# A change to a kernel

A Trainium2 kernel in raw Bass. Each change is traced through the code before it is run; then its result is given, and at the end why.

## The inputs

From the reference program:

~~~python
D_MODEL = 1024
BATCH = 1
SEQ = 256
DEPTH = 1
LRU_WIDTH = 1024
LRU_BLOCKS = 16
LRU_BLOCK_W = LRU_WIDTH // LRU_BLOCKS
CONV_WIDTH = 4
LRU_C = 8.0
HEAD_DIM = 64
N_Q_HEADS = 16
N_KV_HEADS = 4
Q_PER_KV = N_Q_HEADS // N_KV_HEADS
ATTN_WIDTH = N_Q_HEADS * HEAD_DIM
KV_WIDTH = N_KV_HEADS * HEAD_DIM
WINDOW = 128
BLOCK = 128
ROPE_THETA = 10000.0
D_FF = 2816
MACARON_SCALE = 0.5
NORM_EPS = 1e-6
MASK_VALUE = -1e30
IN_WIDTH = 2 * LRU_WIDTH + ATTN_WIDTH + 2 * KV_WIDTH + 2 * D_MODEL
IN_SPLITS = (
    LRU_WIDTH,
    2 * LRU_WIDTH,
    2 * LRU_WIDTH + ATTN_WIDTH,
    2 * LRU_WIDTH + ATTN_WIDTH + KV_WIDTH,
    2 * LRU_WIDTH + ATTN_WIDTH + 2 * KV_WIDTH,
    2 * LRU_WIDTH + ATTN_WIDTH + 2 * KV_WIDTH + D_MODEL,
)
DEPTH_2 = 2
CONV_WIDTH_2 = 512
CONV_GROUPS = 8
CONV_K = 3
MLA_HEADS = 8
MLA_Q_LORA = 256
MLA_KV_LORA = 128
MLA_NOPE = 64
MLA_ROPE = 32
MLA_V = 64
MLA_QK = MLA_NOPE + MLA_ROPE
DIL_PATTERNS = ((128, 1), (512, 4), (2048, 16))
DIL_HEADS = 8
def setup_inputs(seed=0):
    out = dict(first_inputs(seed))
    for name, value in second_inputs(seed + 1).items():
        if name != "x":
            out[name + "_2"] = value
    return out
def setup_inputs(seed=0):
    import zlib
    import numpy as np
    out = dict(_drawn_inputs(seed))
    spreads = {}
    factors = {'lru_b_a': 8.0,
     'lru_b_x': 8.0,
     'attn_sinks': 2.697,
     'ffn2_post_g': 3.133,
     'norm_g_2': 4.304,
     'b_gate_2': 4.319,
     'conv_b_2': 25.754,
     'q_a_norm_g_2': 8.0,
     'kv_a_norm_g_2': 8.0,
     'mla_q_norm_g_2': 8.0,
     'mla_k_norm_g_2': 8.0,
     'dil_q_norm_g_2': 30.447,
     'dil_k_norm_g_2': 30.14}
    for name, (base, spread) in spreads.items():
        noise = np.random.default_rng([zlib.crc32(name.encode()), seed]).standard_normal(out[name].shape)
        drawn = base * np.exp(spread * noise) if base else spread * noise
        out[name] = jnp.asarray(drawn.astype(out[name].dtype))
    for name, factor in factors.items():
        out[name] = (out[name] * factor).astype(out[name].dtype)
    return out
~~~

## The kernel

This version passes the check below. Parts that the changes do not touch are left out, as marked.

~~~python
import math
from contextlib import ExitStack
import concourse.bass as bass
import numpy as np
from concourse import mybir
F32 = mybir.dt.float32
F32R = mybir.dt.float32r
ALU = mybir.AluOpType
ACT = mybir.ActivationFunctionType
AX = mybir.AxisListType
P = 128
SEQ = 256
TOK = SEQ // P
D = 1024
KD = D // P
D_FF = 2816
FF_STEP = 256
FF_STEPS = D_FF // FF_STEP
# ... lines 19 to 23 left out
ROW = 2048
# ... lines 25 to 27 left out
HEAD = 64
HALF = HEAD // 2
Q_HEADS = 16
# ... lines 31 to 33 left out
MLA_HEADS = 8
NOPE = 64
ROPE2 = 32
QK = NOPE + ROPE2
# ... lines 38 to 47 left out
FFN_TILES = 6 * FF_STEPS
MIX_CHUNKS = 17
MIX_TILES = 4 * MIX_CHUNKS
FFN1_AT = 0
MIX_AT = FFN1_AT + FFN_TILES
FFN2_AT = MIX_AT + MIX_TILES
# ... lines 54 to 59 left out
def slot_windows():
# ... lines 61 to 67 left out
    for layer in range(LAYERS):
        at, after = layer_at(layer), layer_at(layer + 1)
# ... lines 70 to 72 left out
def plan_slots():
# ... lines 74 to 76 left out
    for t in range(ALL_TILES):
        free = [(max(after, taken.get(s, 0)), s) for s, first, end, after in wins if first <= t < end]
        at, s = min(free)
        slot_of.append(s)
        free_at.append(at)
        taken[s] = t + 1
    return slot_of, free_at
# ... lines 84 to 90 stand in the diff
C_ROPE2 = C_ROPE1 + 2 * TOK * HALF
N_CONST = C_ROPE2 + 2 * TOK * (ROPE2 // 2)
# ... lines 93 to 97 left out
L_GCOL = L_GK + ROPE2
N_LP = L_GCOL + 2
GATE_CHUNKS = 6
def At(base, layer=0, per=0):
    return base + layer * per
class Steps:
    def __init__(self, eng, sem):
        self.eng, self.sem, self.n = eng, sem, 0
# ... lines 106 to 130 left out
def block_program(nc, x, weights, consts, params1, gains, lru_w, layer_params, gate_bias, out):
    ctx = ExitStack()
    with ctx:
        def sb(name, shape, dt=F32, align=32):
            return ctx.enter_context(nc.sbuf_tensor(name, shape, dt, align_bytes=align))
        def sem(name):
            return ctx.enter_context(nc.semaphore(name))
# ... lines 138 to 140 left out
        x_hi = sb("x_hi", [P, KD, SEQ], F32R, ROW)
        x_lo = sb("x_lo", [P, KD, SEQ], F32R, ROW)
# ... lines 143 to 146 left out
        res = sb("res", [P, TOK, D])
        norm = sb("norm", [P, TOK, D])
        cst = sb("cst", [P, N_CONST])
# ... lines 150 to 156 left out
        sum_recip = sb("sum_recip", [P, TOK * Q_HEADS])
# ... lines 158 to 163 stand in the diff
        rope1 = cst[:, C_ROPE1:C_ROPE1 + 2 * TOK * HALF].rearrange("p (c t i) -> p c t i", c=2, t=TOK)
        rope2 = cst[:, C_ROPE2:N_CONST].rearrange("p (c t i) -> p c t i", c=2, t=TOK)
# ... lines 166 to 171 left out
        def view(at, *shape):
            n = int(np.prod(shape))
            assert at + n <= ARENA, (at, shape)
            flat = arena[:, at:at + n]
            if len(shape) == 1:
                return flat
            names = "abcd"[:len(shape)]
            return flat.rearrange(f"p ({' '.join(names)}) -> p {' '.join(names)}",
                                  **{n_: s for n_, s in zip(names[:-1], shape[:-1])})
# ... lines 181 to 191 left out
        gate_t = view(5888, 2, TOK, D)
# ... lines 193 to 200 left out
        gelu = norm[:, :, :].rearrange("p t (f s) -> p (t f) s", s=SEQ)
# ... lines 202 to 218 left out
        a_z = view(17664, 4, SEQ)
# ... lines 220 to 226 stand in the diff
                return w_hi[:, s, :], w_lo[:, s, :]
# ... lines 228 to 231 left out
        psum = ctx.enter_context(nc.psum_tensor("psum", [P, 8, 512], F32))
        def gate_bank(i, tok):
# ... lines 234 to 239 stand in the diff
            return psum[:, 2 * (fill % 2):2 * (fill % 2) + 2, :]
# ... lines 241 to 246 left out
        def wide(b, n):
            return psum[:, b:8, :].rearrange("p b n -> p (b n)")[:, 0:n]
        raw_loaded = [sem(f"raw_loaded{i}") for i in range(RAW)]
        pre_loaded = [sem(f"pre_loaded{i}") for i in range(5)]
        gate_done = sem("gate_done")
        pre_scaled = sem("pre_scaled")
# ... lines 253 to 259 stand in the diff
        gain_loaded = sem("gain_loaded")
        layer_loaded = sem("layer_loaded")
        bias_loaded = sem("bias_loaded")
        x_ready = sem("x_ready")
# ... lines 264 to 272 left out
        norm_turned = sem("norm_turned")
        norm_hi = sem("norm_hi")
        norm_lo = sem("norm_lo")
# ... lines 276 to 283 left out
        act_freed = sem("act_freed")
# ... lines 285 to 326 left out
        merged_hi = sem("merged_hi")
        merged_lo = sem("merged_lo")
# ... lines 329 to 366 left out
            return base + (4 * chunk if chunk < 3 else 4 * chunk + 3)
# ... lines 368 to 381 stand in the diff
            for h in range(2):
                part = slice(512 * h, 512 * (h + 1))
                sp.wait_ge(x_ready, done + 2 + h)
                sp.dma_start(out[P:2 * P, part], res[:, 1, part]).then_inc(x_stored, 16)
            sp.wait_ge(x_stored, 16 * 3)
        @block.gpsimd
        def _(pool):
# ... lines 389 to 391 left out
            def inverse_root(at, n, width, done, factor=1.0):
# ... lines 393 to 398 left out
                pool.tensor_tensor(rstd[:, at:at + n], mean[:, 0:n], power[:, 0:n], ALU.pow).then_inc(done, 1)
# ... lines 400 to 433 left out
        def _(act):
            step = Steps(act, act_step)
            next_tile = 0
            def split_hi(t):
# ... lines 438 to 440 left out
                act.activation(slot(t)[0], raw[:, t % RAW, :], ACT.Copy).then_inc(hi_ready, 1)
            def refill(done, most=2):
                nonlocal next_tile
                for _ in range(most):
                    if next_tile < ALL_TILES and FREE_AT[next_tile] <= done:
                        split_hi(next_tile)
# ... lines 447 to 453 stand in the diff
                act.activation(junk, res[:, tok, :], ACT.Square,
                               accum_out=squares[:, tok:tok + 1]).then_inc(squares_ready, 1)
            def post_square(n, tok, last):
                if tok == 0:
                    act.wait_ge(first_rows_done, n + 1)
                else:
                    act.wait_ge(weights_used, last)
                act.activation(norm[:, tok, :], wide(4 + 2 * tok, D), ACT.Square,
                               accum_out=squares[:, 2 + tok:3 + tok]).then_inc(post_squares, 1)
            def x_copy(n, tok):
                for b in range(2):
                    act.wait_ge(norm_turned, 4 * n + 2 * tok + b + 1)
# ... lines 466 to 473 stand in the diff
                                   src[:, 512 * b:512 * (b + 1)], ACT.Copy, scale=scale).then_inc(done, 1)
            def load_gain(n):
                act.dma_start(gain_row, gains[n, :, :]).then_inc(gain_loaded, 16)
            def load_layer(l):
                act.dma_start(lp, layer_params[l, :, :]).then_inc(layer_loaded, 16)
            def swish(f, i, tok, base):
                if tok == 0:
                    act.wait_ge(gate_done, FF_STEPS * f + i + 1)
                else:
                    act.wait_ge(weights_used, gate_tile(base, i) + 4)
                n = 2 * (FF_STEPS * f + i) + tok
                if i:
                    act.wait_ge(half_swish, n - 1)
                else:
                    act.wait_ge(scale_ready, 2 * (TOK * f + tok) + 1)
                act.activation(ff_t[:, tok, :], psum[:, gate_bank(i, tok), 0:FF_STEP], ACT.Tanh,
                               scale=ff_scale[:, tok:tok + 1]).then_inc(swish_tanh, 1)
# ... lines 491 to 496 left out
            def block1_scales():
# ... lines 498 to 500 left out
                act.activation(soft[:, 1, :], soft[:, 0, :], ACT.Exp, scale=-1.0).then_inc(abs_exp, 1)
            def ffn(f, base):
# ... lines 503 to 515 left out
                swish_first = f == 1
                if swish_first:
                    swish(f, 1, 0, base)
# ... lines 519 to 528 stand in the diff
                for i in range(2, FF_STEPS - 1):
# ... lines 530 to 537 left out
                        refill(g + 5)
# ... lines 539 to 545 stand in the diff
                    if f == 0 and i == 7:
# ... lines 547 to 550 left out
                swish(f, i, 0, base)
# ... lines 552 to 559 stand in the diff
                refill(g + 2, 1)
                swish(f, i, 1, base)
# ... lines 562 to 577 left out
            def probs_copy(u):
                act.wait_ge(probs_turned, u)
# ... lines 580 to 594 stand in the diff
            act.dma_start(lru_blocks.rearrange("p a f d -> p (a f d)"), lru_w).then_inc(lru_loaded, 16)
# ... lines 596 to 598 left out
            act.activation(kv_tok, pair(F_KV), ACT.Copy).then_inc(act_freed, 1)
# ... lines 600 to 608 left out
            def lru_half(half):
                fs = slice(4 * half, 4 * half + 4)
                act.wait_ge(lru_ready, half + 1)
                act.activation(y1_hi[:, fs, :], gelu[:, fs, :], ACT.Copy, scale=0.5).then_inc(lru_hi, 1)
            def tanh_part(half, which):
# ... lines 614 to 620 left out
                ins.then_inc(act_freed, 1)
# ... lines 622 to 632 left out
            for c in range(2, MIX_CHUNKS - 2):
                t = At(MIX_AT + 4 * c)
                u = c - 6
                if c == 5:
                    act.wait_ge(qk_turned, 1)
                    act.activation(q_t[:, 0:4, :].rearrange("p a s -> p (a s)"), wide(4, 1024), ACT.Copy,
# ... lines 639 to 644 stand in the diff
                if c in (2, 3):
                    h = c - 2
                    act.activation(q_tok[:, :, h * 512:(h + 1) * 512], pair(F_Q0 + h), ACT.Copy).then_inc(act_freed, 1)
                if c in (4, 5):
                    h = c - 4
                    act.activation(xb[:, 4 * h:4 * h + 4, CONV1 - 1:XB_W],
                                   pair(F_XB0 + h).rearrange("p b (f s) -> p (b f) s", s=SEQ), ACT.Copy
                                   ).then_inc(act_freed, 1)
                    act.wait_ge(edge_cleared, 1)
                    act.wait_ge(*freed(F_XB0 + h))
                    for f in range(4 * h, 4 * h + 4):
                        ins = act.activation(xc[:, f, :], xb[:, f, 0:SEQ], ACT.Identity,
# ... lines 657 to 666 stand in the diff
                    tanh_part(0, 1)
                    act.wait_ge(*freed(F_GATE1))
                    act.activation(lru_e.rearrange("p f s -> p (f s)"), gelu.rearrange("p f s -> p (f s)"), ACT.Square
                                   ).then_inc(gelu_squared, 1)
                if 8 <= c <= 11:
                    j = c - 8
                    act.activation(gate_t[:, j // 2, :, (j % 2) * 512:(j % 2 + 1) * 512],
                                   pair((F_GL0, F_GL1, F_GA0, F_GA1)[j]), ACT.Tanh, scale=0.5).then_inc(act_freed, 1)
                if c == 5:
                    act.wait_ge(qk_turned, 2)
                    act.activation(k_t.rearrange("p a s -> p (a s)"), psum[:, 4, :], ACT.Copy).then_inc(k_copied, 1)
                if c == 8:
# ... lines 679 to 681 left out
                    act.activation(lru_e.rearrange("p f s -> p (f s)"), lru_e.rearrange("p f s -> p (f s)"),
                                   ACT.Tanh, scale=GELU_C * GELU_A).then_inc(gelu_tanh, 1)
# ... lines 684 to 738 left out
            for l in range(LAYERS):
# ... lines 740 to 748 left out
                rows_dil = [[(j * 512, (j + 1) * 512, qt * DIL_HEADS + h) for j, h in enumerate(heads)]
# ... lines 750 to 762 stand in the diff
                    act.activation(probs[:, :].rearrange("p (t n) -> p t n", t=TOK), z, ACT.Square
                                   ).then_inc(dil_squares, 1)
# ... lines 765 to 773 left out
                for c in range(1, LAYER_CHUNKS + 2):
# ... lines 775 to 782 left out
                    if c == 3:
# ... lines 784 to 788 left out
                        act.activation(mla_v.rearrange("p t (h n) -> p (t h) n", n=HEAD), up[:, :, NOPE:P],
                                       ACT.Copy).then_inc(up_copied, 1)
                    if c != 3 and c < LAYER_CHUNKS + 1:
                        chunk_done(t)
                    if c == 1:
# ... lines 794 to 800 left out
                        act.activation(z[:, :, 0:416], pair(0)[:, :, 0:416], ACT.Copy).then_inc(act_freed, 1)
# ... lines 802 to 810 stand in the diff
                        z = norm[:, c - 11, :].rearrange("p (t n) -> p t n", t=TOK)
                        act.activation(z, pair(fill_of(c - 1)), ACT.Tanh, scale=0.5).then_inc(silu_tanh, 1)
                    if c == 13:
                        act.wait_ge(values_ready, At(UB + 3, l, UNITS_LAYER))
                        act.activation(a_c, pair(fill_of(c - 1)).rearrange("p b (f s) -> p (b f) s", s=SEQ), ACT.Copy
                                       ).then_inc(act_freed, 1)
                    if c == 16:
                        act.activation(a_z, pair(fill_of(c - 1)).rearrange("p b (f s) -> p (b f) s", s=SEQ), ACT.Tanh,
                                       scale=0.5).then_inc(silu_tanh, 1)
# ... lines 820 to 822 left out
                    if 17 <= c <= 22:
# ... lines 824 to 826 left out
                        act.activation(pre, pre, ACT.Tanh, scale=0.5).then_inc(gate_squashed, 1)
# ... lines 828 to 841 left out
                    if c == 8:
                        for r in range(2):
                            act.wait_ge(mla_turned, At(r + 1, l, 4))
                            act.activation(mla_t[0:QK, 4 * r:4 * r + 4, :].rearrange("p h s -> p (h s)"),
                                           wide((6, 4)[r % 2], 1024)[0:QK, :], ACT.Copy,
                                           scale=lp[0:QK, L_GCOL + r // 2:L_GCOL + r // 2 + 1]
# ... lines 848 to 852 left out
                    if c == 8:
                        for r in range(2, 4):
                            act.wait_ge(mla_turned, At(r + 1, l, 4))
                            act.activation(mla_t[0:QK, 4 * r:4 * r + 4, :].rearrange("p h s -> p (h s)"),
                                           wide((6, 4)[r % 2], 1024)[0:QK, :], ACT.Copy,
# ... lines 858 to 866 stand in the diff
                        for tok in range(TOK):
                            act.activation(qk[:, tok, 0:MLA_HEADS, :].rearrange("p h n -> p (h n)"),
                                           wide(2 * ((3 + tok) % 2), MLA_HEADS * QK), ACT.Copy).then_inc(act_freed, 1)
# ... lines 870 to 873 left out
                    if c == 17:
                        act.wait_ge(ya_ready, At(1, l, 1))
                        act.activation(y1_hi[:, 0:4, :], a_z, ACT.Copy, scale=0.5).then_inc(ya_hi, 1)
# ... lines 877 to 902 left out
        def _(dve):
# ... lines 904 to 909 left out
            def refill(done, most=2):
                nonlocal next_tile
                for _ in range(most):
                    if next_tile < ALL_TILES and FREE_AT[next_tile] <= done:
                        split_lo(next_tile)
                        next_tile += 1
            def rest(out_, in_, scale, hi):
                return dve.scalar_tensor_tensor(out_, in_, scale, hi.bitcast(F32), ALU.mult, ALU.subtract)
            def bank_rests(lo, hi, f0, src, scale, copied, n, done):
                for b in range(2):
                    fs = slice(f0 + 2 * b, f0 + 2 * b + 2)
                    dve.wait_ge(copied, (n + (b + 1)))
                    rest(lo[:, fs, :].rearrange("p f s -> p (f s)"), src[:, 512 * b:512 * (b + 1)], scale,
                         hi[:, fs, :].rearrange("p f s -> p (f s)")).then_inc(done, 1)
# ... lines 924 to 927 left out
            def post_add(n, tok):
                dve.wait_ge(post_rstd, TOK * n + tok + 1)
                dve.scalar_tensor_tensor(res[:, tok, :], norm[:, tok, :], rstd[:, 2 + tok:3 + tok],
# ... lines 931 to 941 stand in the diff
                dve.scalar_tensor_tensor(norm[:, tok, :], res[:, tok, :], rstd[:, tok:tok + 1], pre_rows[n],
                                         ALU.mult, ALU.mult).then_inc(pre_scaled, 1)
# ... lines 944 to 952 stand in the diff
                dve.tensor_scalar(ff_scale[:, tok:tok + 1], root, 0.5, None, ALU.mult).then_inc(scale_ready, 1)
                dve.scalar_tensor_tensor(ff_scale[:, TOK + tok:TOK + tok + 1], root, 0.5, root, ALU.mult, ALU.mult
                                         ).then_inc(scale_ready, 1)
# ... lines 956 to 969 left out
            def hidden_rest(f, i, toks):
# ... lines 971 to 973 left out
                dve.tensor_tensor(y1_lo[:, h:h + 2, cols],
                                  psum[:, 2, :].rearrange("p (a s) -> p a s", s=SEQ)[:, :, cols],
# ... lines 976 to 982 stand in the diff
                    swish_scales(1, 1)
# ... lines 984 to 994 left out
# ... lines 995 to 1007 stand in the diff
# ... lines 1008 to 1021 left out
# ... lines 1022 to 1030 stand in the diff
                swiglu(f, i, (1,))
                refill(g + 2, 1)
                x_rest(2 * f + 1, 0)
# ... lines 1034 to 1074 left out
            def block1_constants(part):
# ... lines 1076 to 1088 left out
                if part == 1:
                    step.link(dve.tensor_tensor(poly, poly, t_, ALU.mult))
                    step.link(dve.tensor_scalar(t_, par[:, B_LAM:B_LAM + KD], -1.0, 0.0, ALU.mult, ALU.max))
# ... lines 1092 to 1104 stand in the diff
            for q in range(1, 4):
                refill(MIX_AT + q)
            temps = [probs[:, 0:512], probs[:, 512:], probs_t[:, 0:512], probs_t[:, 512:]]
# ... lines 1108 to 1272 left out
            x_rest(2, 0)
            refill(t + 4, 1)
# ... lines 1275 to 1284 stand in the diff
                base = At(LAYER_AT, l, LAYER_TILES)
# ... lines 1286 to 1295 left out
                def dil_sum(j):
                    dve.wait_ge(dil_squares, At(j + 1, l, 6))
                    at = 8 + 16 * (j % 2)
                    dve.tensor_reduce(squares[:, at:at + 16], probs[:, :].rearrange("p (h n) -> p h n", n=HEAD), AX.X,
                                      ALU.add).then_inc(dil_sums, 1)
                def dil_norm(j):
                    at = 8 + 16 * (j % 2)
# ... lines 1303 to 1309 left out
                def conv2(taps):
                    for tap in taps:
                        for f in range(4):
                            w = L_CONVW + 4 * tap + f
                            if tap == 0:
                                ins = dve.tensor_scalar(a_y[:, f, :], conv_in[:, f, 0:SEQ], lp[:, w:w + 1],
                                                        lp[:, L_CONVB + f:L_CONVB + f + 1], ALU.mult, ALU.add)
                            else:
                                ins = dve.scalar_tensor_tensor(a_y[:, f, :], conv_in[:, f, tap:tap + SEQ],
                                                               lp[:, w:w + 1], a_y[:, f, :], ALU.mult, ALU.add)
                            step.mark(ins)
                        step.sync()
# ... lines 1322 to 1354 left out
                for c in range(1, LAYER_CHUNKS + 2):
# ... lines 1356 to 1364 left out
                    if c == 14:
                        dve.wait_ge(weights_used, t)
                        dve.wait_ge(*freed(fill_of(12), l))
                        step.link(dve.tensor_tensor(conv_in[:, :, CONV2 - 1:], a_c,
                                                    pair(fill_of(13)).rearrange("p b (f s) -> p (b f) s", s=SEQ),
# ... lines 1370 to 1376 stand in the diff
                                                    ALU.mult))
# ... lines 1378 to 1470 left out
                    if c == 6:
                        for n, at in enumerate((L_GQ, L_GK)):
                            part = qk[:, :, n * MLA_HEADS:(n + 1) * MLA_HEADS, NOPE:]
# ... lines 1474 to 1486 left out
                        gate_heads(1, (0, 0, P, 1), gate_of(0)).then_inc(values_read, 1)
# ... lines 1488 to 1494 stand in the diff
                        rest(y1_lo[:, 0:4, :], a_z, 0.5, y1_hi[:, 0:4, :]).then_inc(ya_lo, 1)
# ... lines 1496 to 1498 left out
                refill(t, 1)
# ... lines 1500 to 1507 stand in the diff
                refill(t + 4)
                bank_rests(x_lo, x_hi, 4, second_half(fill_of(LAYER_CHUNKS) + 4), 0.5, merged_hi, At(6, l, 4),
                           merged_lo)
                refill(t + 5)
                dve.wait_ge(first_rows_done, 4 + l)
                dve.tensor_tensor(res[:, 0, :], res[:, 0, :], wide(4, D), ALU.add).then_inc(x_ready, 1)
                if l + 1 < LAYERS:
# ... lines 1515 to 1520 left out
                    dve.tensor_tensor(res[:, 1, :], res[:, 1, :], wide(6, D), ALU.add).then_inc(x_ready, 1)
# ... lines 1522 to 1533 left out
        def _(pe):
# ... lines 1535 to 1589 left out
                ins.then_inc(weights_used, 1)
# ... lines 1591 to 1604 stand in the diff
                ins = norm_product(2 * f, gate_tile(At(FFN1_AT, f, FFN2_AT - FFN1_AT), i) + q, tok, q,
                                   psum[:, gate_bank(i, tok), :])
                if tok == 0 and q == 3:
                    ins.then_inc(gate_done, 1)
            def down(f, i, tok, j):
                last = i == FF_STEPS - 1
                if j == 0:
                    pe.wait_ge(hidden_lo, hidden_count(f, i, (tok,) if last else (0, 1)))
                h = 2 * (i % 2)
                t = At(FFN1_AT, f, FFN2_AT - FFN1_AT) + (FFN_TILES - 2 if last else 6 * i + 8) + j
                ins = one_half(t, tok, (y1_hi[:, h:, :], y1_lo[:, h:, :]), (j,), D,
                               lambda tok_, n0, n1: wide(4 + 2 * tok_, D)[:, n0:n1], i == 0 and j == 0, last and j == 1)
                if last and tok == 0 and j == 1:
                    ins.then_inc(first_rows_done, 1)
            def turn_hidden(f, i, toks):
                for tok in toks:
                    pe.wait_ge(hidden_ready, TOK * (FF_STEPS * f + i) + tok + 1)
                    for j in range(2):
                        ins = turn(psum[:, 2, j * SEQ + tok * P:j * SEQ + (tok + 1) * P],
                                   (ff_a, ff_b)[i % 2][:, tok, j * P:(j + 1) * P])
                ins.then_inc(hidden_turned, 1)
# ... lines 1626 to 1640 stand in the diff
                            if q == 0 and tok == 1:
                                pe.wait_ge(hidden_ready, 1)
                            gate(0, 1, tok, q)
                        if q == 1:
                            turn_hidden(0, 0, both)
                else:
# ... lines 1647 to 1654 stand in the diff
                    gate(1, 1, 0, 3)
# ... lines 1656 to 1682 left out
                for q in range(4):
# ... lines 1684 to 1694 stand in the diff
                turn_norm(2 * f + 1, 0)
                down(f, i - 1, 1, 1)
# ... lines 1697 to 1723 left out
            def values(outs):
                for out_, blocks, vs in outs:
                    for n, (b, v) in enumerate(zip(blocks, vs)):
# ... lines 1727 to 1735 stand in the diff
                return q_t[HEAD * (h % 2):HEAD * (h % 2 + 1), h // 2, qt * P:(qt + 1) * P]
# ... lines 1737 to 2019 left out
def weight_tiles(named):
    tiles = []
    def chunk(w, c0, width=512, ks=2):
        part = w[:, c0:c0 + width]
# ... lines 2024 to 2037 left out
        def down(i):
            chunk(w_down[i * FF_STEP:(i + 1) * FF_STEP], 0, D, 1)
# ... lines 2040 to 2046 left out
    gate, xbr, q, kv, g_lru, g_attn = 0, 1024, 2048, 3072, 3584, 4608
# ... lines 2048 to 2051 left out
    for at in (xbr, gate, g_lru, g_attn):
# ... lines 2053 to 2070 left out
        for at in [dq + 1024] + [dk + 512 * g for g in range(3)] + [dv + 512 * g for g in range(3)] + [
                b_z, c_z, a_c, a_x, a_b, a_z] + [gates + 512 * g for g in range(GATE_CHUNKS)]:
# ... lines 2073 to 2077 left out
    assert len(tiles) == ALL_TILES, (len(tiles), ALL_TILES)
# ... lines 2079 to 2086 stand in the diff
    c[:, C_MASK1:C_MASK1 + SEQ] = np.where((back >= 0) & (back < P), 0.0, NEG)
    c[:, C_MASK2:C_MASK2 + SEQ] = np.where(back >= 0, 0.0, NEG)
    place = np.arange(SEQ)
    token = STRIDE * (place % (SEQ // STRIDE)) + place // (SEQ // STRIDE)
    tiles = [(0, 0, place), (0, 1, place), (1, 0, place[:P]), (2, 0, place[:P])]
    at = C_DIL
    for g, qt, keys in tiles:
        dist = token[qt * P:(qt + 1) * P, None] - token[keys][None, :]
        ok = (dist >= 0) & (dist % DILATIONS[g] == 0) & (dist <= DILATIONS[g] * DIL_BACK)
        c[:, at:at + len(keys)] = np.where(ok, dist, BIG)
        at += len(keys)
    for at, half in ((C_ROPE1, HALF), (C_ROPE2, ROPE2 // 2)):
        inv = np.float32(10000.0) ** (-np.arange(half, dtype=np.float32) / np.float32(half))
        ang = np.arange(SEQ, dtype=np.float32)[:, None] * inv[None, :]
        table = np.stack([np.cos(ang), np.sin(ang)]).astype(np.float32).reshape(2, TOK, P, half)
        c[:, at:at + 2 * TOK * half] = table.transpose(2, 0, 1, 3).reshape(P, -1)
    return c
def columns(v):
    return v.reshape(-1, P).T
def kernel(**inputs):
# ... lines 2107 to 2109 left out
    params1 = np.concatenate(
        [columns(named[n][0]) for n in ("ffn1_pre_g", "mix_pre_g", "ffn2_pre_g")]
        + [columns(named["conv_w"][0, k]) for k in range(CONV1)]
# ... lines 2113 to 2119 stand in the diff
        for f in range(KD):
            for i in range(2):
                part = slice(HEAD * i, HEAD * (i + 1))
                lru_w[part, a, f, part] = w[2 * f + i]
    lru_w = lru_w.reshape(P, -1)
    layer_params = np.stack([np.concatenate(
# ... lines 2126 to 2132 left out
           for n in ("mla_q_norm_g_2", "mla_k_norm_g_2")], 1)
# ... lines 2134 to 2140 stand in the diff
    arrays = {k: np.ascontiguousarray(v) for k, v in arrays.items()}
# ... lines 2142 to 2147 left out
~~~

## The check

Each version is built for the chip and then run in the instruction-level simulator with its race detector on. The run must end, and the outputs must be finite and agree with the reference within bounds. A version can fail by a data race, a semaphore race, a deadlock, NaN or inf, wrong values, a read of memory that it has not written, or a refusal by the build. The simulator fills memory that was never written with NaN and refuses most reads of bytes that still belong to an earlier tile.

## Change 1, to the kernel above

~~~diff
--- before.py
+++ after.py
@@ -84,7 +84,8 @@
 SLOT_OF, FREE_AT = plan_slots()
 PAIRED = [(0, 0), (0, 1), (1, 0), (1, 1), (0, 2), (0, 3), (1, 2), (1, 3)]
 C_IDENT = 0
-C_MASK1 = C_IDENT + P
+C_GAIN = C_IDENT + P
+C_MASK1 = C_GAIN + KD
 C_MASK2 = C_MASK1 + SEQ
 C_DIL = C_MASK2 + SEQ
 C_ROPE1 = C_DIL + DIL_GROUPS * SEQ
@@ -158,6 +159,7 @@
         probs = sb("probs", [P, 1024])
         probs_t = sb("probs_t", [P, 1024])
         ident = cst[:, C_IDENT:C_IDENT + P]
+        first_gain = cst[:, C_GAIN:C_GAIN + KD]
         mask_window = cst[:, C_MASK1:C_MASK1 + SEQ]
         mask_causal = cst[:, C_MASK2:C_MASK2 + SEQ]
         dil_dist = cst[:, C_DIL:C_DIL + DIL_GROUPS * SEQ]
@@ -220,7 +222,7 @@
         merged2 = view(17664, TOK, D)
         merge_tmp2 = view(17664 + 2048, TOK, 512)
         ff_b = view(11008, TOK, FF_STEP)
-        pre_rows = [view(2304, D), view(3328, D), view(2304, D), view(5888, D), view(9472, D)]
+        pre_rows = [None, view(3328, D), view(2304, D), view(5888, D), view(9472, D)]
         def slot(t):
             s = SLOT_OF[t]
             if s < BASE_SLOTS:
@@ -234,6 +236,9 @@
             return (0, 1, 3)[(2 * i + tok) % 3]
         def gate_tile(base, i):
             return base + 6 * i - 2 if i else base
+        FIRST = (slice(0, D // 2), slice(D // 2, D))
+        def norm_count(n, tok, b):
+            return 4 * n + 4 + 2 * tok + b + 1 if n else 4 * tok + b + 1
         def hidden_count(f, i, toks):
             return (FF_STEPS + 1) * f + i + 1 + (toks[0] if len(toks) == 1 else 0)
         def pair(fill):
@@ -253,7 +258,7 @@
         hi_ready = sem("hi_ready")
         lo_ready = sem("lo_ready")
         weights_used = sem("weights_used")
-        x_loaded = [sem(f"x_loaded{i}") for i in range(TOK)]
+        x_loaded = [sem(f"x_loaded{i}") for i in range(TOK + 1)]
         ident_loaded = sem("ident_loaded")
         params_loaded = sem("params_loaded")
         small_loaded = sem("small_loaded")
@@ -368,14 +373,15 @@
         block = ctx.enter_context(nc.Block())
         @block.sync
         def _(sp):
-            sp.dma_start(res[:, 0, :], x[0:P, :]).then_inc(x_loaded[0], 16)
-            sp.dma_start(pre_rows[0], gains[3, :, :]).then_inc(pre_loaded[0], 16)
+            sp.dma_start(res[:, 0, FIRST[0]], x[0:P, FIRST[0]]).then_inc(x_loaded[0], 16)
             for t in range(ALL_TILES):
                 if t >= RAW:
                     sp.wait_ge(lo_ready, t - RAW + 1)
                 sp.dma_start(raw[:, t % RAW, :], weights[t, :, :]).then_inc(raw_loaded[t % RAW], 16)
-                if t == 0:
-                    sp.dma_start(res[:, 1, :], x[P:2 * P, :]).then_inc(x_loaded[1], 16)
+                if t == 1:
+                    sp.dma_start(res[:, 0, FIRST[1]], x[0:P, FIRST[1]]).then_inc(x_loaded[1], 16)
+                if t == 2:
+                    sp.dma_start(res[:, 1, :], x[P:2 * P, :]).then_inc(x_loaded[2], 16)
             done = TOK * (2 + LAYERS)
             sp.wait_ge(x_ready, done + 1)
             sp.dma_start(out[0:P, :], res[:, 0, :]).then_inc(x_stored, 16)
@@ -447,7 +453,8 @@
                         next_tile += 1
             def pre_square(n, tok):
                 if n == 0:
-                    act.wait_ge(x_loaded[tok], 16)
+                    act.wait_ge(x_loaded[2 * tok], 16)
+                    act.wait_ge(x_loaded[1], 16)
                 else:
                     act.wait_ge(x_ready, TOK * (n - 1) + tok + 1)
                 junk = probs[:, :] if n in (0, 2) else norm[:, tok, :]
@@ -466,8 +473,17 @@
                     act.activation(x_hi[:, 4 * b:4 * b + 4, tok * P:(tok + 1) * P],
                                    psum[:, 4 + 2 * tok + b, :].rearrange("p (k s) -> p k s", s=P), ACT.Copy
                                    ).then_inc(norm_hi, 1)
+            def first_copy(tok, ks):
+                for k in ks:
+                    if k % 4 == 0:
+                        act.wait_ge(norm_turned, 2 * tok + k // 4 + 1)
+                    ins = act.activation(x_hi[:, k, tok * P:(tok + 1) * P],
+                                         psum[:, 4 + 2 * tok + k // 4, (k % 4) * P:(k % 4 + 1) * P], ACT.Copy,
+                                         scale=first_gain[:, k:k + 1])
+                    if k % 2:
+                        ins.then_inc(norm_hi, 1)
             def load_pre(n):
-                act.dma_start(pre_rows[n], gains[3 + n, :, :]).then_inc(pre_loaded[n], 16)
+                act.dma_start(pre_rows[n], gains[2 + n, :, :]).then_inc(pre_loaded[n], 16)
             def bank_copies(dst, f0, src, scale, done):
                 for b in range(2):
                     act.activation(dst[:, f0 + 2 * b:f0 + 2 * b + 2, :].rearrange("p f s -> p (f s)"),
@@ -519,10 +535,12 @@
                 refill(base + 5)
                 hidden_copy(f, 0, (0, 1))
                 refill(base + 6)
-                refill(base + 7)
                 if not swish_first:
                     swish(f, 1, 0, base)
-                swish(f, 1, 1, base)
+                    swish(f, 1, 1, base)
+                refill(base + 7)
+                if swish_first:
+                    swish(f, 1, 1, base)
                 refill(base + 8)
                 hidden_copy(f, 1, (0, 1))
                 refill(base + 9)
@@ -539,7 +557,7 @@
                     if f == 0 and i == 2:
                         act.dma_start(par, params1).then_inc(params_loaded, 16)
                     if f == 0 and i == 3:
-                        act.dma_start(cst[:, P:], consts[:, P:]).then_inc(small_loaded, 16)
+                        act.dma_start(cst[:, C_MASK1:], consts[:, C_MASK1:]).then_inc(small_loaded, 16)
                     if f == 0 and i == 5:
                         block1_scales()
                         load_gain(0)
@@ -552,8 +570,8 @@
                 refill(g - 2)
                 hidden_copy(f, i, (0,))
                 refill(g - 1)
+                post_square(2 * f, 0, base + FFN_TILES)
                 refill(g)
-                post_square(2 * f, 0, base + FFN_TILES)
                 refill(g, 1)
                 refill(g, 1)
                 pre_square(2 * f + 1, 0)
@@ -580,15 +598,18 @@
                 act.activation(probs_t[:, 0:512], psum[:, 4, :], ACT.Copy).then_inc(probs_act, 1)
             def chunk_done(at):
                 act.wait_ge(weights_used, at)
-            act.dma_start(ident, consts[:, C_IDENT:C_IDENT + P]).then_inc(ident_loaded, 16)
+            act.dma_start(cst[:, 0:C_MASK1], consts[:, 0:C_MASK1]).then_inc(ident_loaded, 16)
             act.wait_ge(power_set, 1)
             act.activation(scores_max[:, 0:1], power[:, 0:1], ACT.Tanh)
-            pre_square(0, 0)
-            refill(0, 1)
-            x_copy(0, 0)
+            act.wait_ge(ident_loaded, 16)
+            first_copy(0, range(0, 4))
             refill(0, 1)
             refill(0, 1)
-            x_copy(0, 1)
+            first_copy(0, range(4, 8))
+            refill(0, 1)
+            refill(0, 1)
+            first_copy(1, range(8))
+            pre_square(0, 0)
             pre_square(0, 1)
             ffn(0, FFN1_AT)
             x_copy(1, 1)
@@ -639,6 +660,10 @@
                                    scale=HEAD ** -0.5).then_inc(q_copied, 1)
                 if 0 <= u - 1 < len(UNITS1):
                     probs_copy(At(u))
+                if c == 7:
+                    chunk_done(t)
+                    act.activation(gelu[:, 4:8, :], pair(F_GATE1).rearrange("p b (f s) -> p (b f) s", s=SEQ), ACT.Copy
+                                   ).then_inc(act_freed, 1)
                 refill(t)
                 if 1 <= c <= 11:
                     chunk_done(t)
@@ -657,10 +682,8 @@
                                              scale=par[:, B_CONVW + f:B_CONVW + f + 1],
                                              bias=par[:, B_CONVB + f:B_CONVB + f + 1])
                     ins.then_inc(conv_begun, 1)
-                if c in (6, 7):
-                    h = c - 6
-                    act.activation(gelu[:, 4 * h:4 * h + 4, :],
-                                   pair(F_GATE0 + h).rearrange("p b (f s) -> p (b f) s", s=SEQ), ACT.Copy
+                if c == 6:
+                    act.activation(gelu[:, 0:4, :], pair(F_GATE0).rearrange("p b (f s) -> p (b f) s", s=SEQ), ACT.Copy
                                    ).then_inc(act_freed, 1)
                 if c == 7:
                     tanh_part(0, 0)
@@ -750,13 +773,15 @@
                             for qt, heads in DIL_UNITS]
                 rows2 = rows_mla + rows_dil
                 UB = len(UNITS1)
-                def dil_chunk(j):
+                def dil_evict(j):
                     z = norm[:, (j + 1) % 2, :].rearrange("p (t n) -> p t n", t=TOK)
                     if j >= 2:
                         act.wait_ge(dil_turned, At(j - 1, l, 6))
                     if j == 1:
                         act.wait_ge(lora_turned, At(1, l, 1))
                     act.activation(z, pair(fill_of(1 + j)), ACT.Copy).then_inc(act_freed, 1)
+                def dil_square(j):
+                    z = norm[:, (j + 1) % 2, :].rearrange("p (t n) -> p t n", t=TOK)
                     if j:
                         act.wait_ge(dil_sums, At(j, l, 6))
                     act.wait_ge(*freed(fill_of(1 + j), l))
@@ -802,9 +827,11 @@
                         act.sem_inc(lora_squares, 1)
                         refill(t)
                     if c == 2:
-                        dil_chunk(0)
+                        dil_evict(0)
+                        dil_square(0)
                     if 4 <= c <= 7:
-                        dil_chunk(c - 2)
+                        dil_evict(c - 2)
+                        dil_square(c - 2)
                     if 8 <= c <= 10:
                         act.activation(dil_v[:, c - 8, :, :], pair(fill_of(c - 1)), ACT.Copy).then_inc(act_freed, 1)
                     if c in (11, 12):
@@ -858,9 +885,10 @@
                                            scale=lp[0:QK, L_GCOL + r // 2:L_GCOL + r // 2 + 1]
                                            ).then_inc(mla_copied, 1)
                     if c == 2:
+                        chunk_done(t + 4)
+                        dil_evict(1)
                         dil_copy(0)
-                        chunk_done(t + 4)
-                        dil_chunk(1)
+                        dil_square(1)
                         refill(t + 4)
                         refill(t + 5)
                         chunk_done(t + 6)
@@ -931,11 +959,8 @@
                                          res[:, tok, :], ALU.mult, ALU.add).then_inc(x_ready, 1)
             def pre_scale(n, tok):
                 dve.wait_ge(pre_loaded[n], 16)
-                if n in (0, 2):
-                    if n:
-                        dve.wait_ge(x_ready, TOK * (n - 1) + tok + 1)
-                    else:
-                        dve.wait_ge(x_loaded[tok], 16)
+                if n == 2:
+                    dve.wait_ge(x_ready, TOK * (n - 1) + tok + 1)
                     dve.tensor_tensor(norm[:, tok, :], res[:, tok, :], pre_rows[n], ALU.mult).then_inc(pre_scaled, 1)
                     return
                 dve.wait_ge(rstd_ready, TOK * n + tok + 1)
@@ -944,9 +969,18 @@
             def x_rest(n, tok):
                 for b in range(2):
                     part = (slice(None), slice(4 * b, 4 * b + 4), slice(tok * P, (tok + 1) * P))
-                    dve.wait_ge(norm_hi, 4 * n + 2 * tok + b + 1)
+                    dve.wait_ge(norm_hi, norm_count(n, tok, b))
                     dve.tensor_tensor(x_lo[part], psum[:, 4 + 2 * tok + b, :].rearrange("p (k s) -> p k s", s=P),
                                       x_hi[part].bitcast(F32), ALU.subtract).then_inc(norm_lo, 1)
+            def first_rest(tok, ks):
+                for k in ks:
+                    if k % 2 == 0:
+                        dve.wait_ge(norm_hi, norm_count(0, tok, k // 2))
+                    part = (slice(None), k, slice(tok * P, (tok + 1) * P))
+                    ins = rest(x_lo[part], psum[:, 4 + 2 * tok + k // 4, (k % 4) * P:(k % 4 + 1) * P],
+                               first_gain[:, k:k + 1], x_hi[part])
+                    if k % 2:
+                        ins.then_inc(norm_lo, 1)
             def swish_scales(f, tok):
                 dve.wait_ge(rstd_ready, 2 * TOK * f + tok + 1)
                 root = rstd[:, tok:tok + 1]
@@ -976,7 +1010,6 @@
                                   y1_hi[:, h:h + 2, cols].bitcast(F32), ALU.subtract).then_inc(hidden_lo, 1)
             def ffn(f, base):
                 if f == 1:
-                    swish_scales(1, 0)
                     swiglu(1, 0, (0,))
                     refill(base, 2)
                     x_rest(2, 1)
@@ -995,13 +1028,12 @@
                 refill(base + 5)
                 hidden_rest(f, 0, (0, 1))
                 refill(base + 6)
-                refill(base + 7)
                 if f == 0:
                     swiglu(0, 1, (0, 1))
-                    refill(base + 8)
-                else:
+                refill(base + 7)
+                if f == 1:
                     swiglu(1, 1, (1,))
-                    refill(base + 8)
+                refill(base + 8)
                 hidden_rest(f, 1, (0, 1))
                 refill(base + 9)
                 for i in range(2, FF_STEPS - 1):
@@ -1022,9 +1054,9 @@
                 refill(g - 2)
                 hidden_rest(f, i, (0,))
                 refill(g - 1)
-                refill(g)
                 post_scale(2 * f, 0)
                 post_add(2 * f, 0)
+                refill(g)
                 refill(g, 1)
                 refill(g, 1)
                 pre_scale(2 * f + 1, 0)
@@ -1092,13 +1124,14 @@
                     step.link(dve.scalar_tensor_tensor(t_, poly, 2.0, t_, ALU.mult, ALU.add))
                     dve.tensor_scalar(c4, t_, -0.5 * LRU_C, None, ALU.mult).then_inc(fold_ready, 1)
             dve.memset(gate_t[:, 0, 0, 0:512], 0.0).then_inc(idle_operand, 1)
-            pre_scale(0, 0)
+            dve.wait_ge(ident_loaded, 16)
+            first_rest(0, range(0, 4))
             refill(0, 1)
-            x_rest(0, 0)
             refill(0, 1)
-            pre_scale(0, 1)
+            first_rest(0, range(4, 8))
             refill(0, 1)
-            x_rest(0, 1)
+            refill(0, 1)
+            first_rest(1, range(8))
             ffn(0, FFN1_AT)
             dve.wait_ge(small_loaded, 16)
             x_rest(1, 1)
@@ -1275,10 +1308,10 @@
             refill(t + 6, 1)
             post_scale(1, 1)
             post_add(1, 1)
-            refill(FFN2_AT, 1)
-            refill(FFN2_AT, 1)
             pre_scale(2, 1)
-            refill(FFN2_AT, 1)
+            swish_scales(1, 0)
+            for _ in range(3):
+                refill(FFN2_AT, 1)
             ffn(1, FFN2_AT)
             step.restart()
             for l in range(LAYERS):
@@ -1370,7 +1403,7 @@
                                                     ALU.mult))
                         dve.sem_inc(dve_freed, 1)
                     if c == 15:
-                        conv2((2,))
+                        conv2((1, 2))
                         dve.wait_ge(weights_used, t)
                         step.link(dve.tensor_tensor(a_y, a_y,
                                                     pair(fill_of(14)).rearrange("p b (f s) -> p (b f) s", s=SEQ),
@@ -1488,7 +1521,7 @@
                     if c == 14:
                         bank_rests(y1_lo, y1_hi, 4, y_feat.rearrange("p f s -> p (f s)"), 0.5, heads_hi, At(4, l, 4),
                                    heads_lo)
-                        conv2((0, 1))
+                        conv2((0,))
                     if c == 17:
                         gate_heads(7, (0, 0, SEQ, 2), gate_of(1)).then_inc(values_read, 1)
                         dve.wait_ge(ya_hi, At(1, l, 1))
@@ -1500,8 +1533,8 @@
                 dve.wait_ge(weights_used, t + 2)
                 add_product(2, 0)
                 refill(t + 1)
+                bank_rests(x_lo, x_hi, 0, wide(4, 1024), 0.5, merged_hi, At(4, l, 4), merged_lo)
                 refill(t + 2)
-                bank_rests(x_lo, x_hi, 0, wide(4, 1024), 0.5, merged_hi, At(4, l, 4), merged_lo)
                 refill(t + 3)
                 dve.wait_ge(weights_used, t + 4)
                 add_product(2, 1)
@@ -1591,14 +1624,20 @@
             def turn(out_, in_):
                 return pe.transpose(out_, in_, ident)
             def turn_norm(n, tok):
-                pe.wait_ge(pre_scaled, TOK * n + tok + 1)
+                pe.wait_ge(pre_scaled, TOK * (n - 1) + tok + 1)
                 for k in range(KD):
                     ins = turn(psum[:, 4 + 2 * tok + k // 4, (k % 4) * P:(k % 4 + 1) * P],
                                norm[:, tok, k * P:(k + 1) * P])
                     if k % 4 == 3:
                         ins.then_inc(norm_turned, 1)
+            def turn_first(tok, b):
+                pe.wait_ge(x_loaded[2 if tok else b], 16)
+                for k in range(4 * b, 4 * b + 4):
+                    ins = turn(psum[:, 4 + 2 * tok + b, (k % 4) * P:(k % 4 + 1) * P],
+                               res[:, tok, k * P:(k + 1) * P])
+                ins.then_inc(norm_turned, 1)
             def norm_product(n, t, tok, q, out_, width=512):
-                pe.wait_ge(norm_lo, 4 * n + 2 * tok + q // 2 + 1)
+                pe.wait_ge(norm_lo, norm_count(n, tok, q // 2 if n else q))
                 return one_half(t, tok, (x_hi, x_lo), (2 * q, 2 * q + 1), width, lambda tok_, n0, n1: out_[:, n0:n1],
                                 q == 0, q == 3)
             def gate(f, i, tok, q):
@@ -1626,15 +1665,16 @@
             def ffn(f, first_piece):
                 both = (0, 1)
                 if f == 0:
-                    turn_norm(0, 0)
+                    turn_first(0, 0)
+                    warm(4)
                     gate(0, 0, 0, 0)
+                    turn_first(0, 1)
                     gate(0, 0, 0, 1)
-                    turn_norm(0, 1)
                     gate(0, 0, 0, 2)
-                    gate(0, 0, 1, 0)
-                    gate(0, 0, 1, 1)
+                    for b in range(2):
+                        turn_first(1, b)
                     gate(0, 0, 0, 3)
-                    for q in (2, 3):
+                    for q in range(4):
                         gate(0, 0, 1, q)
                     for q in range(4):
                         for tok in both:
@@ -1647,8 +1687,8 @@
                     for q in range(4):
                         gate(1, 0, 0, q)
                     gate(1, 1, 0, 0)
+                    turn_norm(2, 1)
                     gate(1, 1, 0, 1)
-                    turn_norm(2, 1)
                     gate(1, 1, 0, 2)
                     for q in range(4):
                         gate(1, 0, 1, q)
@@ -1684,11 +1724,11 @@
                     gate(f, i, 0, q)
                 for j in range(2):
                     down(f, i - 1, 0, j)
+                turn_hidden(f, i, (0,))
                 down(f, i - 2, 1, 0)
-                turn_hidden(f, i, (0,))
-                down(f, i - 2, 1, 1)
                 for j in range(2):
                     down(f, i, 0, j)
+                down(f, i - 2, 1, 1)
                 for q in range(4):
                     gate(f, i, 1, q)
                 down(f, i - 1, 1, 0)
@@ -1727,9 +1767,11 @@
                         ins = pe.matmul(out_, probs_t[:, b * P:(b + 1) * P], v, start=n == 0,
                                         stop=n == len(blocks) - 1)
                 ins.then_inc(values_ready, 1)
+            def warm(n):
+                for _ in range(n):
+                    pe.matmul(psum[:, 0, 0:SEQ], gate_t[:, 0, 0, 0:P], gate_t[:, 0, 0, 0:SEQ], start=True, stop=True)
             pe.wait_ge(idle_operand, 1)
-            for _ in range(4):
-                pe.matmul(psum[:, 0, :], gate_t[:, 0, 0, 0:P], gate_t[:, 0, 0, 0:512], start=True, stop=True)
+            warm(4)
             pe.wait_ge(ident_loaded, 16)
             ffn(0, lambda: norm_product(1, MIX_AT, 0, 0, pair(0)[:, 0, :], 512))
             def q_rows(h, qt):
@@ -2079,8 +2121,9 @@
     return np.stack(tiles)
 def head_order():
     return np.array([(2 * j + i) * (Q_HEADS // KV_HEADS) + g for j in range(2) for g in range(4) for i in range(2)])
-def constants():
+def constants(first_gain):
     c = np.zeros((P, N_CONST), np.float32)
+    c[:, C_GAIN:C_GAIN + KD] = columns(first_gain)
     c[:, C_IDENT:C_IDENT + P] = np.eye(P)
     q, s = np.arange(P)[:, None], np.arange(SEQ)[None, :]
     back = P + q - s
@@ -2113,7 +2156,7 @@
         + [columns(named[n][0]) for n in ("conv_b", "lru_b_a", "lru_b_x", "lru_lambda")]
         + [np.broadcast_to(named["attn_sinks"][0][head_order()], (P, Q_HEADS))], 1)
     gains = np.stack([np.broadcast_to(g, (P, D)) for g in [named[n][0] for n in (
-        "ffn1_post_g", "mix_post_g", "ffn2_post_g", "ffn1_pre_g", "mix_pre_g", "ffn2_pre_g")] + list(named["norm_g_2"])])
+        "ffn1_post_g", "mix_post_g", "ffn2_post_g", "mix_pre_g", "ffn2_pre_g")] + list(named["norm_g_2"])])
     lru_w = np.zeros((P, 2, KD, P), np.float32)
     for a, name in enumerate(("lru_w_a", "lru_w_x")):
         w = named[name][0]
@@ -2134,7 +2177,7 @@
         for l in range(LAYERS)])
     gate_bias = np.broadcast_to(named["b_gate_2"][:, None, :], (LAYERS, P, 3 * D))
     arrays = {
-        "x": named["x"].reshape(SEQ, D), "weights": weight_tiles(named), "consts": constants(),
+        "x": named["x"].reshape(SEQ, D), "weights": weight_tiles(named), "consts": constants(named["ffn1_pre_g"][0]),
         "params1": params1, "gains": gains, "lru_w": lru_w, "layer_params": layer_params,
         "gate_bias": gate_bias,
     }
~~~

### Trace

1. Hunks in order.
- Constants: `C_GAIN` adds KD = 8 columns to `cst` (32 bytes per partition), with view `first_gain`.
- `pre_rows[0]` becomes None. `norm_count` and `FIRST` are new. `x_loaded` has three semaphores.
- SP: x row block 0 loads in two halves, block 1 after raw tile 2. The gain-row load goes.
- ACT: `pre_square(0)` waits, `first_copy` (PSUM banks 4 to 7, `x_hi`, `norm_hi`), gains index 2+n.
- ACT `ffn`: `refill(base + 7)`, `post_square` and the `cst` DMA split move. New opening order.
- ACT mixer: copy of F_GATE1 earlier at c=7. Layer: `dil_chunk` split in two.
- DVE: `pre_scale`, `x_rest`, `first_rest` (banks 4 to 7, `x_lo`, `norm_lo`), refills, `swish_scales(1, 0)`, `conv2` taps and a `bank_rests` move.
- PE: `turn_norm` count, `turn_first`, `norm_product` count, order in `ffn`, `warm`.
- Host: gain column, gains list without `ffn1_pre_g`.

2. Gain data. `columns(v)` gives [P, 8] with column k holding features 128k to 128k+127, and `turn_first` puts feature 128k+p on partition p of block k. `scale=first_gain[:, k:k+1]` therefore matches. The DMA of `cst[:, 0:C_MASK1]` covers identity and gain, and both ACT and DVE wait `ident_loaded` 16. A [P,1] fp32 scale is legal on both engines. The later DMA starts at `C_MASK1`, so it does not rewrite the gain. Gains index: without `ffn1_pre_g`, `mix_pre_g` is at 3 = 2+1 for n=1, and n=2 gets 4. This closes.

3. Counts. `norm_turned` gets one per bank, four in all for n=0, as before. `norm_hi` gets one per odd k: 4 per token, 8 in all. `norm_count(0,0,0)` = 1, `norm_count(0,1,3)` = 8, and `norm_count(1,0,0)` = 9, then 13 for n=2. `norm_lo` has the same counts, with PE waiting on q=0..3 for n=0 because q covers k = 2q, 2q+1. `pre_scaled` now starts at n=1: `TOK * (n - 1) + tok + 1` = 1 for n=1 tok 0 and 4 for n=2 tok 1. Other waiters on these semaphores in unprinted lines cannot be checked.

4. Does the opening deadlock? PE turns bank 4 after `x_loaded[0]`. ACT copies k=0..3 and DVE takes the rests. ACT and DVE then each split two tiles, and `gate(0,0,0,0)` needs `norm_lo` 1 and tile 0. PE then turns bank 5, ACT copies k=4..7, `norm_lo` reaches 4, and two more tiles are split. `gate(0,0,0,1)` uses tile 1 and `norm_lo` 2. `gate(0,0,0,2)` uses tile 2 and `norm_lo` 3. PE turns banks 6 and 7, then `norm_lo` 5 to 8 follow. SP needs only `lo_ready`, which DVE raises in this order. No cycle here.

5. Does the second `warm(4)` read bytes in use? It reads `gate_t[:, 0, 0, 0:256]`, set by the DVE memset that PE waited for. It writes bank 0, which `gate_bank(0, 0)` also uses, but PE writes PSUM in issue order and the gate begins with q == 0 as start. While it runs, tiles 0 and 1 can be split; `plan_slots` picks the lowest slot at equal free time, while the slot layout is left out. `warm` is bound before `ffn` is called.

6. Residual reads. DVE no longer waits `x_loaded`, yet `post_add(0)` reads `res`. It waits `post_rstd`, which is behind ACT, and ACT waits `x_loaded[2*tok]` and `x_loaded[1]` in `pre_square`. For tok 0 that is both halves; for tok 1 it is index 2. Ordered.

7. PSUM banks in the opening. ACT, tok 0: k=0, k=1 (inc to 1), k=2, k=3 (inc to 2), all reading `psum[:, 4, ...]`. DVE: `dve.wait_ge(norm_hi, norm_count(0, tok, k // 2))` is 1 for k=0, then it reads `psum[:, 4, 0:128]`, k=1 next. Does anything hold DVE's k=0 read away from ACT's k=2 read? ACT goes on with no wait at k=2, since `k % 4 == 0` is false. DVE's wait is met by ACT's k=1. So both engines read bank 4, all four quadrants, with nothing ordering them. The same holds for bank 5 (k=4,5 against 6,7), and for banks 6 and 7.

8. Is a read against a read harmless? The Trainium skill's PSUM page says that every pairing of different engines on one bank and quadrant raises `PSUM_COLLISION`, a ScalarE read with a VectorE read included, even at disjoint columns. The replaced `x_copy` read a whole bank in one instruction before its increment, so `x_rest` touched a bank only after ACT had left it; `bank_rests` does likewise. The new pair increment breaks that separation. The remaining doubt is whether the simulator's detector counts two readers.

9. `ffn` tail on PE: `turn_hidden(f, i, (0,))` goes before `down(f, i - 2, 1, 0)`. Blocks i-2 and i share `h = 2 * (i % 2)`. The tok 0 copy overwrites tok 0 columns only, while `down(i-2, 1, *)` reads tok 1 columns. Bank 2 is free because `down(f, i - 1, 0, j)` waited `hidden_lo` of the previous block. The tok 1 weight order is unchanged. `down(f, i, 0, 1)` needs tile base+65 split before `refill(g)`, now after `post_square` on ACT and `post_add` on DVE; the slot count is left out.

10. `refill(base + 7)` after the swish for f=0: `swish(0, 1, 1)` waits `weights_used` 8, needing tiles 4 to 7. Four are split at the start and `refill(base + 5)` and `refill(base + 6)` can split two each, plus unprinted calls. ACT and DVE move alike.

11. `swish_scales(1, 0)` earlier keeps its `scale_ready` order before tok 1, and waits `rstd_ready` 5. The ACT lines that feed it are left out. `turn_norm(2, 1)` writes banks 6 and 7 only after `pre_scaled` 4, which follows `post_add(1, 1)`.

12. `conv2((0,))` at c=14 and `conv2((1, 2))` at c=15 keep tap order, with `step.sync()` after each tap. At c=7 the F_GATE1 copy repeats `chunk_done(t)` first, and `tanh_part(0, 0)` still follows it. `dil_evict(1)` waits `chunk_done(t + 4)` and `lora_turned` before writing norm row 0; `dil_copy` is left out. These give no printed fault.

13. Weighing. Counts, gain layout and the opening's order hold. The fault met first is the same-bank read by ACT and DVE in `first_copy` and `first_rest`, unordered by any printed wait. Slot-dependent stalls are only possible. The forecast is a PSUM bank conflict, with real doubt over whether two reads are reported.

Verdict before the run: it fails with a data race (chance of passing: 46 in 100).

### Result

The version failed with a data race.

~~~text
PsumBankConflict: PSUM bank conflict (core 0): DVE READ(psum) and the earlier Activation READ(psum) both use PSUM bank 4, partitions 0-31, and nothing orders them: the earlier instruction is Activation instruction #6 and engine DVE is only synchronized with Activation instructions through #4.
Prior Instruction I-1096 : ACT Activation out=[dt.float32r@x_hi_set+768:[[2048, 128], [1, 128]]] in=[dt.float32@psum_set+2432:[[4096, 128], [1, 128]], 0, dt.float32@cst_set+131:[[1608, 128], [1, 1]], 0] func=ActivationFunctionType.Copy  update:S[norm_hi]++1
Current Instruction I-3217 : DVE TensorScalarPtr wait:S[norm_hi]>=1 out=[dt.float32r@x_lo_set:[[2048, 128], [1, 128]]] in=[dt.float32@psum_set+2048:[[4096, 128], [1, 128]], dt.float32@cst_set+128:[[1608, 128], [1, 1]], dt.float32@x_hi_set:[[2048, 128], [1, 128]]] op0=AluOpType.mult reverse0=False op1=AluOpType.subtract reverse1=False apply_transpose=False is_tensor_scalar_addr=False is_scalar_tensor_tensor=True is_tensor_tensor_scan=False negate_second_output=False 
~~~

## Trying a fix

Step 7 found this fault. DVE's `norm_hi` >= 1 covers Activation only through #4 (k=1); #6 reads `psum_set+2432`, which is k=3 in bank 4. A repair can hold `first_rest` until the whole bank is copied, for all four banks; waiting in DVE keeps ACT's copies undelayed.

~~~diff
--- before.py
+++ after.py
@@ -975,6 +975,6 @@
             def first_rest(tok, ks):
                 for k in ks:
-                    if k % 2 == 0:
-                        dve.wait_ge(norm_hi, norm_count(0, tok, k // 2))
+                    if k % 4 == 0:
+                        dve.wait_ge(norm_hi, norm_count(0, tok, k // 2 + 1))
                     part = (slice(None), k, slice(tok * P, (tok + 1) * P))
                     ins = rest(x_lo[part], psum[:, 4 + 2 * tok + k // 4, (k % 4) * P:(k % 4 + 1) * P],
~~~

DVE now waits for `norm_hi` 2, 4, 6 and 8 before banks 4, 5, 6 and 7, each raised by ACT's last read of that bank. ACT needs nothing from DVE between those reads, so no cycle arises, and `norm_lo` still counts pairs. The remaining risk is a second fault hidden so far, in the moved refills, the second `warm(4)` or the reordered layer code, where left-out lines decide. A pass is more likely than not. Chance of passing: 80 in 100.

The patched version failed with a data race.

~~~text
RaceCondition: Single-core race (core 0)
WRITE(probs) without proper synchronization with prior op WRITE(probs) which is Activation instruction #23, but this WRITE is only synchronized with Activation instructions through #13.
Prior Instruction I-1122 : ACT Activation wait:S[x_loaded1]>=16 out=[dt.float32@probs_set:[[1024, 128], [1, 1024]], dt.float32@squares_set:[[80, 128], [1, 1]]] in=[dt.float32@res_set:[[2048, 128], [1, 1024]], 0, 1, 0] func=ActivationFunctionType.Square  update:S[squares_ready]++1
Current Instruction I-1125 : ACT Activation wait:S[x_loaded1]>=16 out=[dt.float32@probs_set:[[1024, 128], [1, 1024]], dt.float32@squares_set+1:[[80, 128], [1, 1]]] in=[dt.float32@res_set+1024:[[2048, 128], [1, 1024]], 0, 1, 0] func=ActivationFunctionType.Square  update:S[squares_ready]++1
~~~

### A second try, on top of the first

The first fault is gone; one that it hid now shows. The message says that `pre_square(0, 1)` (I-1125) writes all of `probs` as junk output after `pre_square(0, 0)` (I-1122, Activation #23) wrote the same bytes, while ACT has proof of its own instructions only through #13. Before the change `x_copy(0, 0)` and `x_copy(0, 1)` stood between the two squares, and their round trip over DVE and PE (`norm_hi`, `norm_lo`, then `norm_turned`) gave that proof. The change calls both squares back to back after `first_copy(1, range(8))`, and queue order is not completion. The repair tried here makes the second square wait for the first. `squares_ready` is raised by the first itself, so a wait for 1 on it is enough and keeps the new order.

~~~diff
--- before.py
+++ after.py
@@ -456,4 +456,6 @@
                     act.wait_ge(x_loaded[2 * tok], 16)
                     act.wait_ge(x_loaded[1], 16)
+                    if tok:
+                        act.wait_ge(squares_ready, 1)
                 else:
                     act.wait_ge(x_ready, TOK * (n - 1) + tok + 1)
~~~

`squares_ready` reaches 1 when the first square ends, and the second square's increment comes after the wait, so neither a cycle nor a semaphore race follows, provided that nothing else raises the semaphore earlier, which is likely. Later ACT work waits `scale_ready`, which likely follows both squares. The opening should then be clean. A third fault may still hide in the `ffn` tail or the layer code, so a pass is likely but not sure. Chance of passing: 77 in 100.

The patched version passed the check.

The pass confirms both waits together; neither was passed alone, and the patched version was not run on a chip. Together they cure both faults. What is given up is part of the change: `first_rest` no longer starts on a pair while ACT copies the other pair of that bank, so only the `norm_lo` increments still work per pair. That nothing else raises `squares_ready` earlier was a guess at left-out lines, and the run raised no objection. The first try was too wide in saying that ACT's copies stay undelayed and that ACT needs nothing from DVE between its last reads of the banks. That does not hold between banks 4 and 5: ACT's copy of bank 5 waits for `norm_turned` 2, which PE raises after `gate(0, 0, 0, 0)`, hence after DVE's `norm_lo` 1. There is still no cycle there, because DVE's rests of bank 4 wait only for ACT's copies of bank 4.

## Why change 1 failed

Two rules decide. The simulator's check and the Trainium skill's PSUM page ask for an order between two engines on one bank and quadrant, reads included. Before the change, `x_copy` read a whole bank in one instruction and raised `norm_hi` on it, so `x_rest` came to a bank that ACT had left.

The second rule is the check's: of two ScalarE writes to the same bytes, the second needs proof that the first has completed; the place in the queue does not give it. Both squares of norm 0 use `probs` as output. Formerly the second stood behind `x_copy(0, 1)`, which waited for `norm_turned` 3. PE raised that after `gate(0, 0, 0, 0)`, hence after `norm_lo` 1, hence after a `norm_hi` that ACT raised behind the first square. With the squares placed together, their waits on `x_loaded` prove only that the input has landed.

A chip would be harmed by the first fault where the reads overlap: the page reports `PSUM_COLLISION` and wrong data for a ScalarE read with a VectorE read. For the second fault no run shows any harm on a chip: the two writes overlap only in output that the code names `junk`.

The trace in hindsight. Steps 7 and 8 decided the first fault, and both hold: the pair increment inside a four-block bank, and the PSUM page's rule on two readers. The result settles step 8's doubt: the detector does count two reads. No run reported the conflicts that step 7 puts in banks 5, 6 and 7; the first run stopped at bank 4.

The trace missed the second fault. Step 6 looked at `pre_square` only for its reads of `res`, not for its output `probs`, and step 13 was too wide in saying that the opening's order holds. Listing what stood between the two squares before the change would have shown the lost wait.

Steps 3, 5, 9, 10, 11 and 12 rested partly on left-out waiters, slots, refills or copies. The patched version keeps those changed orders, so its pass suggests that in the simulator they give no failure.

To carry over. When a per-bank PSUM handoff between ACT and DVE is cut into smaller increments, check that every access of one engine to a bank and quadrant is ordered, by a wait on one side or the other, against every access of the other engine there, reads included; and when instructions of one engine are moved next to each other, check whether they write the same bytes, junk outputs included, and whether the work that stood between them carried the wait that ordered them.
